# A change to a kernel

A Trainium2 kernel in raw Bass. Each change is traced through the code before it is run; then its result is given, and at the end why.

## The inputs

From the reference program:

~~~python
D_MODEL = 1024
BATCH = 1
SEQ = 256
DEPTH = 2
PLE_DIM = 256
MLA_HEADS = 8
MLA_NOPE = 64
MLA_ROPE = 32
MLA_V = 64
MLA_QK = MLA_NOPE + MLA_ROPE
MLA_Q_LORA = 384
MLA_KV_LORA = 128
ROPE_THETA = 10000.0
Q_BLOCK = 128
FNET_GROUPS = 4
GQA_Q_HEADS = 8
GQA_KV_HEADS = 2
GQA_GROUP = GQA_Q_HEADS // GQA_KV_HEADS
GQA_HEAD_DIM = 64
WINDOW = 128
WIN_BLOCK = 128
FFN_DIM = -(-8 * D_MODEL // (3 * 256)) * 256
RMS_EPS = 1e-6
IN_SPLITS = (MLA_Q_LORA, MLA_KV_LORA, MLA_ROPE,
             GQA_Q_HEADS * GQA_HEAD_DIM, GQA_KV_HEADS * GQA_HEAD_DIM, GQA_KV_HEADS * GQA_HEAD_DIM,
             D_MODEL, D_MODEL, D_MODEL)
IN_COLS = sum(IN_SPLITS)
N_HEADS = 16
HEAD_DIM = 64
ATTN_DIM = N_HEADS * HEAD_DIM
ROT_DIM = HEAD_DIM // 4
ROPE_THETA_2 = 500000.0
D_FF = 2816
FFN_RESIDUAL_WEIGHT = 0.5
N_A_LAYERS = DEPTH // 2
N_B_LAYERS = DEPTH - N_A_LAYERS
DILATION_PAIRS = ((128, 1), (512, 4), (2048, 16))
MOBA_BLOCK = 256
MOBA_TOPK = 3
MOBA_Q_CHUNK = 32
def setup_inputs(seed=0):
    out = dict(first_inputs(seed))
    for name, value in second_inputs(seed + 1).items():
        if name != "x":
            out[name + "_2"] = value
    return out
def setup_inputs(seed=0):
    import zlib
    import numpy as np
    out = dict(_drawn_inputs(seed))
    spreads = {}
    factors = {'mla_q_norm': 3.635,
     'gqa_sink': 5.743,
     'ffn1_norm_2': 8.0,
     'mix_norm_2': 8.0,
     'ffn2_norm_2': 8.0,
     'kv_norm_2': 8.0,
     'final_norm_2': 2.727}
    for name, (base, spread) in spreads.items():
        noise = np.random.default_rng([zlib.crc32(name.encode()), seed]).standard_normal(out[name].shape)
        drawn = base * np.exp(spread * noise) if base else spread * noise
        out[name] = __import__('jax').numpy.asarray(drawn.astype(out[name].dtype))
    for name, factor in factors.items():
        out[name] = (out[name] * factor).astype(out[name].dtype)
    return out
~~~

## The kernel

This version passes the check below. Parts that the changes do not touch are left out, as marked.

~~~python
import math
from collections import namedtuple
from contextlib import ExitStack
import numpy as np
import concourse.bass as bass
from concourse import mybir
P = 128
S = 256
T = S // P
D = 1024
DT = D // P
DEPTH = 2
PLE = 256
EPS = 1e-6
H1 = 8
NOPE, ROPE, VD = 64, 32, 64
QK = NOPE + ROPE
Q_LORA, KV_LORA = 384, 128
LORA = Q_LORA + KV_LORA
G_HD, G_KV = 64, 2
# ... lines 21 to 34 left out
SLOTS = 3
UW = 2048
# ... lines 37 to 56 left out
HF_Z, HF_UQ, HF_UKV, HF_F, HF_GB, HF_BB, HF_GA, HF_BA, HF_GC, HF_BC, HF_OUT, HF_PROJ, HF_DOWN, HF_PG = (
# ... lines 58 to 85 left out
BY_DMA = ("landed", "gain_in", "aux_in")
PER_LAYER = dict(
    landed=32 * UNITS1 // SLOTS, hi=UNITS1, lo=UNITS1,
    half_done=len(HALF1), turn_done=len(TURN1), score_done=2 * H1, gu_done=2 * NCH, pair_done=H1,
    half_hi=3 * FGROUPS, mirror_hi=FGROUPS, mirror_lo=FGROUPS, turn_hi=TURN_HI1.count("1"), pair_hi=H1,
# ... lines 91 to 98 stand in the diff
        PER_LAYER[f"{_c}_read_{_e}"] = _one.count(_e)
PER_CHUNK = dict(landed=32, hi=3, lo=3, used=2, gu_done=2, gu_read_v=2, silu=1, inner_hi=1, inner_lo=1,
                 times=2, low_half=2)
def unit_ends():
# ... lines 103 to 118 left out
    one += [("half_done", HF_UQ + 2), ("half_done", HF_UQ + 4), ("half_done", HF_UKV + 2)]
# ... lines 120 to 135 left out
class Ready:
    def __init__(self, before=None, amid=None, rest=None, seam=False, rows_first=False, in_parts=None):
        self.before = before or (lambda t, kt: None)
        self.amid = amid or (lambda t, kt: None)
        self.rest = rest or (lambda t, kt: None)
# ... lines 141 to 149 left out
    def at(self, name, n):
        key = {"landed": "landed", "gain_in": "gain_in"}.get(name.rstrip("0123456789"), name)
        per = PER_LAYER[key]
        if self.layer is None:
            v = DEPTH * per + n
        elif n >= 0:
            v = self.layer * per + n
        else:
            assert DEPTH == 2
            v = self.layer * (per + n)
        if self.chunk is not None:
            v = v + self.chunk * PER_CHUNK[key]
        return v if key in BY_DMA else v + BASE
# ... lines 163 to 181 left out
def two_blocks(nc, A, out):
    ctx = ExitStack()
    with ctx:
# ... lines 185 to 189 left out
        raw = sb("raw", [P, SLOTS, UW])
        whi = sb("whi", [P, SLOTS, UW], F32R)
        wlo = sb("wlo", [P, SLOTS, UW], F32R)
        xs = sb("xs", [P, T, D])
        h = sb("h", [P, T * D])
        both = sb("act", [P, DT, 2, S], F32R)
# ... lines 196 to 206 left out
        mask = sb("mask", [P, T, S])
        alibi = sb("alibi", [P, 2, T, S])
# ... lines 209 to 214 left out
        cs1 = sb("cs1", [P, 2, T, ROPE // 2])
        angles = sb("angles", [P, 2, T, ROPE // 2])
# ... lines 217 to 222 left out
        freq = sb("freq", [P, ROPE // 2])
        block1 = ExitStack()
        with block1:
            def b1(name, shape, dt=F32):
                return block1.enter_context(nc.sbuf_tensor(name, shape, dt))
            kfull = under("kfull", [P, T, H1, QK])
# ... lines 229 to 257 left out
            qT2 = b2("qT2", [P, H2 // 2, S])
            kT2 = b2("kT2", [P, H2 // 2, S])
            o2_hi = b2("o2_hi", [P, DT, S], F32R)
            o2_lo = b2("o2_lo", [P, DT, S], F32R)
        ps = ctx.enter_context(nc.psum_tensor("ps", [P, 8, 512], F32))
# ... lines 263 to 268 stand in the diff
        df = dist_at[:, 2 * S:4 * S].rearrange("p (t n) -> p t n", t=T)
        def scale_places(w):
            flat = q2[:, 0, :] if w.layer is None else dist_at
            return (flat[:, 0:S], flat[:, S:2 * S].rearrange("p (t n) -> p t n", t=T),
                    flat[:, 2 * S:4 * S].rearrange("p (j n) -> p j n", j=CH // P))
        sems = {}
        def sem(name):
            if name not in sems:
                sems[name] = ctx.enter_context(nc.semaphore(name))
            return sems[name]
        counted = [sem(name) for name in PER_LAYER if name not in BY_DMA]
        landed = [sem(f"landed{s}") for s in range(SLOTS)]
        s_in = {n: sem(f"in_{n}") for n in ("x0", "x1", "gain", "pos", "const", "mask", "out", "out_r")}
# ... lines 282 to 301 left out
        def u_view(buf, u, kts, cols):
            return buf[:, u % SLOTS, 0:kts * cols].rearrange("p (k n) -> p k n", k=kts)
        def unit_words(u):
            if u < U_UQ:
                c = u // 2
                return 4 * (Z_CUTS[c + 1] - Z_CUTS[c])
            if u < U_UKV:
                return 3 * (H1 * QK // 2)
            return {U_UKV: 1024, U_DFT: 2 * 3 * FCOLS}.get(u, UW)
        @blk.sync
        def _(sp):
            w = Place()
            def load(u, parts):
                sp.wait_ge(sem("lo"), w.at("lo", u - SLOTS + 1))
                assert len(parts) == 2
                for dst, src in parts:
                    sp.dma_start(dst, src).then_inc(landed[u % SLOTS], 16)
# ... lines 319 to 321 left out
            def wide(u, name, li, k0, n0=0):
                v = u_view(raw, u, 2, D)
                load(u, [(v[:, k:k + 1, :], block(name, li, k0 + k, 1, n0, D)) for k in range(2)])
            def ffn_units(u, names, li):
                wg, wu, wd = names
                def gu(u, k0, n0):
                    v = raw[:, u % SLOTS, :].rearrange("p (k g n) -> p k g n", k=4, g=2)
# ... lines 329 to 436 left out
        def _(pe):
# ... lines 438 to 444 left out
            def unit_there(u):
                pe.wait_ge(sem("lo"), w.at("lo", u + 1))
            def unit_hi_there(u):
                pe.wait_ge(sem("hi"), w.at("hi", u + 1))
# ... lines 449 to 480 left out
            def low_weights_there(u, ready):
                if ready.in_parts == u:
                    pe.wait_ge(sem("out_lo"), w.at("out_lo", 1))
# ... lines 484 to 509 left out
            def rows(k, name, n, src=None, ahead=AHEAD_TWO, first_turned=False, rows_first=False, in_parts=None):
# ... lines 511 to 531 left out
                def rest(t, kt):
                    if kt % 4 == 0:
                        was_read("turn", k + 2 * t + kt // 4)
# ... lines 535 to 552 left out
                                last.then_inc(sem("half_done"), 1)
                            elif t == T - 1:
                                last.then_inc(sem("used"), 1)
            def ffn(u, gu, tn, hf, ready, between=None, by_columns=False):
# ... lines 557 to 627 left out
                def down_by_columns(u, tn):
                    hi, lo = tail[:, 0], tail[:, 1]
                    vh, vl = u_view(whi, u, 2, D), u_view(wlo, u, 2, D)
                    was_read("turn", tn + 1)
                    for n, done in ((0, s_end_left), (1, sem("half_done"))):
                        cols = slice(n * 512, (n + 1) * 512)
                        product([([ps[:, 6 + n, :]], hi[:, k, P:S], lo[:, k, P:S],
                                  [vh[:, k, cols]], [vl[:, k, cols]]) for k in range(2)],
                                False, True).then_inc(done, 1)
                def down(u, c, tiles=range(T), between=None):
                    unit_there(u)
                    start, stop = c == 0, c == NCH - 1
                    hi, lo = (tail[:, 0], tail[:, 1]) if stop else (hid_hi, hid_lo)
# ... lines 641 to 655 left out
                            last.then_inc(sem("half_done"), 1)
# ... lines 657 to 684 left out
            def head(i, sc, tn, q, k, v, causal):
# ... lines 686 to 697 left out
                def turn_probs():
# ... lines 699 to 703 left out
                    pe.wait_ge(sem("probs"), w.at("probs", sc + 1))
# ... lines 705 to 771 left out
            def layer1():
                ready = rows(TN_MIX, "h_ready", 0, ahead=AHEAD_ONE, first_turned=True, rows_first=True)[0]
                for c in range(3):
                    cols = Z_CUTS[c + 1] - Z_CUTS[c]
                    for t in range(T):
# ... lines 777 to 784 left out
                        for j in range(2):
                            u = U_Z + 2 * c + j
                            vh, vl = u_view(whi, u, 4, cols), u_view(wlo, u, 4, cols)
# ... lines 788 to 794 left out
                        last.then_inc(sem("half_done"), 1)
                cols = H1 * QK // 2
                for j in range(2):
                    u = U_UQ + j
                    unit_there(u)
                    vh, vl = u_view(whi, u, 3, cols), u_view(wlo, u, 3, cols)
                    for t in range(T):
                        free_before("half", HF_UQ + 2 * j + t)
# ... lines 803 to 807 left out
                        last.then_inc(sem("half_done"), 1)
# ... lines 809 to 812 left out
                def turn_grouped_keys():
                    pe.wait_ge(sem("kc_ready"), w.at("kc_ready", 1))
                    for t in range(T):
                        turn(TN_KC + t, lambda j: (zs[:, t, Z_KC:Z_KC + P], kswap[:, t, :])[j], 2)
                unit_there(U_UKV)
# ... lines 818 to 823 stand in the diff
                                     [vl[:, 0, n * 512:(n + 1) * 512] for n in range(2)])], True, True)
                    last.then_inc(sem("half_done"), 1)
                dh, dl = u_view(whi, U_DFT, 2, 3 * FCOLS), u_view(wlo, U_DFT, 2, 3 * FCOLS)
                def over_width(g, between=None):
                    for t in range(T):
# ... lines 829 to 835 left out
                        last.then_inc(sem("half_done"), 1)
                def over_tokens(g):
# ... lines 838 to 845 left out
                    for t in range(T):
                        for part, c0 in ((0, FCOLS), (1, 2 * FCOLS)):
                            a = part * P
# ... lines 849 to 854 left out
                    last.then_inc(sem("half_done"), 1)
                unit_there(U_DFT)
                over_width(0)
                pe.wait_ge(sem("q_ready"), w.at("q_ready", 2))
                for e in range(4):
                    g, t = e // 2, e % 2
                    turn(TN_Q + e, lambda j: hq[:, t, 4 * g + j, :], 4, QK, e)
                pe.wait_ge(sem("k_ready"), w.at("k_ready", 1))
                was_read("half", HF_UKV + 1)
                pe.wait_ge(sem("kv_late"), w.at("kv_late", 1))
                for e in range(4):
                    g, t = e // 2, e % 2
                    was_read("turn", TN_Q + e)
                    turn(TN_K + e, lambda j: kfull[:, t, 4 * g + j, :], 4, QK, e)
# ... lines 869 to 871 left out
                for i in range(H1):
                    heads.append(head(i, i, TN_HEAD + i, halves2(qT[0:QK, i, :]), kT[0:QK, i, :],
                                      v1[:, :, i, :], False))
                for i in range(H1):
                    n, odd = i // (H1 // G_KV), i % 2
                    part = slice(G_HD * odd, G_HD * (odd + 1))
                    heads.append(head(i, H1 + i, TN_HEAD + H1 + i, halves2(qcT[part, i // 2, :]),
                                      kcT[part, 0 if n == odd else 1, :],
                                      vc[:, :, n * G_HD:(n + 1) * G_HD], False))
                def half_job(i, hi, lo, tiles=range(T)):
                    u, c, j = U_GATE_B + i, i // 2, i % 2
                    unit_there(u)
                    vh, vl = u_view(whi, u, 4, D // 2), u_view(wlo, u, 4, D // 2)
# ... lines 885 to 892 left out
                            last.then_inc(sem("half_done"), 1)
# ... lines 894 to 937 left out
                    last.then_inc(sem("half_done"), 1)
# ... lines 939 to 999 left out
            def heads_here(sc):
                nonlocal tn
                heads = []
                for i in range(H2):
                    part = slice(HD2 * (i % 2), HD2 * (i % 2 + 1))
# ... lines 1005 to 1022 left out
                    last.then_inc(sem("half_done"), 1)
# ... lines 1024 to 1040 left out
                        last.then_inc(sem("half_done"), 1)
# ... lines 1042 to 1072 left out
                last_block(last, pair, 0, 1).then_inc(sem("half_done"), 1)
# ... lines 1074 to 1076 left out
                last_block(last, pair, 1, 1).then_inc(sem("half_done"), 1)
# ... lines 1078 to 1115 left out
        def _(act):
            w = Place()
            done = [0]
            def split(n, halves=False, ended=False):
                for _ in range(n):
                    u = done[0]
                    if w.layer is None and u == len(ENDS2):
                        return
                    act.wait_ge(landed[u % SLOTS], w.at(f"landed{u % SLOTS}", 32 * (u // SLOTS + 1)))
                    if not at_start:
                        name, k = w.end_of(u - SLOTS)
                        act.wait_ge(sem(name), w.at(name, k))
                    words = unit_words(u) if w.layer is not None else UW
                    in_two = halves or (w.layer is not None and UNITS1 <= u < UNITS1 + 2)
                    half = words // 2 if in_two else 0
                    if in_two:
                        nc.scalar.activation(whi[:, u % SLOTS, 0:half], raw[:, u % SLOTS, 0:half], ACT.Copy)\
                            .then_inc(s_split_half if ended else sem("first_hi"), 1)
                    nc.scalar.activation(whi[:, u % SLOTS, half:words], raw[:, u % SLOTS, half:words], ACT.Copy)\
                        .then_inc(sem("hi"), 1)
                    done[0] += 1
# ... lines 1137 to 1150 left out
            def half_there(hf):
                act.wait_ge(sem("half_done"), w.at("half_done", hf + 1))
            def half_bank(hf, banks=1):
                return ps[:, 4 + 2 * (hf % 2):4 + 2 * (hf % 2) + banks, :].rearrange("p b n -> p (b n)")
            def square(n, src, scale=None):
                words = src.shape[-1]
# ... lines 1157 to 1162 left out
            def ffn(gu, tn, norm, between=None):
# ... lines 1164 to 1194 left out
                with act.Fori(0, COLUMNS) as i:
# ... lines 1196 to 1202 left out
                    name, k = w.end_of(done[0] - SLOTS)
# ... lines 1204 to 1207 left out
                done[0] += 3 * (COLUMNS - 1)
# ... lines 1209 to 1216 left out
            def exps(i, scale=None, sink_h=None, causal=False):
# ... lines 1218 to 1221 left out
                else:
                    act.wait_ge(sem("shift"), w.at("shift", i + 1))
# ... lines 1224 to 1231 left out
                last.then_inc(sem("expd" if scale is None else "score_read_a"), 1)
# ... lines 1233 to 1248 left out
            def layer1():
# ... lines 1250 to 1256 left out
                nc.scalar.activation(cs1[:, :, :, :], angles[:, :, :, :], ACT.Sin).then_inc(sem("trig"), 1)
                split(2)
                for t in range(T):
                    turned_hi(TN_C + t, co_hi[:, :, t * P:(t + 1) * P])
                split(2)
                cols = H1 * QK // 2
                for j in range(2):
                    for t in range(T):
                        half_there(HF_UQ + 2 * j + t)
                        nc.scalar.activation(h[:, t * 2 * cols + j * cols:t * 2 * cols + (j + 1) * cols],
                                             half_bank(HF_UQ + 2 * j + t)[:, 0:cols], ACT.Copy)\
                            .then_inc(sem("half_read_a"), 1)
                    if j == 0:
                        split(1)
                def split_part(c):
                    u = done[0]
                    if c == 0:
                        act.wait_ge(landed[u % SLOTS], w.at(f"landed{u % SLOTS}", 32 * (u // SLOTS + 1)))
                        name, k = w.end_of(u - SLOTS)
                        act.wait_ge(sem(name), w.at(name, k))
                    part = slice(c * unit_words(u) // 2, (c + 1) * unit_words(u) // 2)
                    ins = nc.scalar.activation(whi[:, u % SLOTS, part], raw[:, u % SLOTS, part], ACT.Copy)
                    if c == 1:
                        ins.then_inc(sem("hi"), 1)
                        done[0] += 1
                early = slice(0, H1 // 2)
                for t in range(T):
                    half_there(HF_UKV + t)
                    kv = half_bank(HF_UKV + t, 2).rearrange("p (h c) -> p h c", h=H1)
                    nc.scalar.activation(kfull[:, t, early, 0:NOPE], kv[:, early, 0:NOPE], ACT.Copy)
                    nc.scalar.activation(v1[:, t, early, :], kv[:, early, NOPE:NOPE + VD], ACT.Copy)\
                        .then_inc(sem("half_read_a"), 1)
                def width_hi(g):
                    for t in range(T):
                        hf = HF_F + 3 * g + t
                        half_there(hf)
                        nc.scalar.activation(fa_hi[:, t, 0:FCOLS], half_bank(hf)[:, 0:FCOLS], ACT.Identity,
                                             scale=scale_of(w, t))\
                            .then_inc(sem("half_hi"), 1)
                def tokens_hi(g):
                    hf = HF_F + 3 * g + 2
                    half_there(hf)
                    bank = half_bank(hf)
# ... lines 1300 to 1305 left out
                split_part(0)
                width_hi(0)
                for k, dst in ((TN_Q, qT), (TN_K, kT)):
                    if k == TN_K:
                        split_part(1)
                    for g in range(2):
                        turned_copy(k + 2 * g, dst[0:QK, 4 * g:4 * g + 4, 0:P], 4, QK, 2 * g)
                heads = 2 * H1
                def head_exps(i):
                    if i < H1:
                        exps(i, scale=float(QK) ** -0.5)
# ... lines 1317 to 1331 left out
                                                 ACT.Sigmoid, scale=scale_of(w, t)).then_inc(sem("half_read_a"), 1)
# ... lines 1333 to 1359 left out
                            .then_inc(sem("half_read_a"), 1)
# ... lines 1361 to 1373 left out
                    nc.scalar.activation(gate[:, t, :], src, ACT.Copy).then_inc(sem("half_read_a"), 1)
# ... lines 1375 to 1402 left out
                        .then_inc(sem("half_read_a"), 1)
# ... lines 1404 to 1427 left out
            for g, (there, n) in enumerate(((s_turned, 1), (sem("h_ready"), w.at("h_ready", 1)))):
# ... lines 1429 to 1480 left out
                        .then_inc(sem("half_read_a"), 1)
# ... lines 1482 to 1489 left out
                                     scale=scale_of(w, norm + t)).then_inc(sem("half_read_a"), 1)
# ... lines 1491 to 1565 left out
        def _(dve):
            w = Place()
            done = [0]
            links = [0]
            def link(ins):
                ins.then_inc(sem("v_link"), 1)
                links[0] += 1
                dve.wait_ge(sem("v_link"), w.at("v_link", links[0]))
            def split(n):
                for _ in range(n):
                    u = done[0]
                    if w.layer is None and u == len(ENDS2):
                        return
                    dve.wait_ge(sem("hi"), w.at("hi", u + 1))
                    words = unit_words(u) if w.layer is not None else UW
                    nc.vector.tensor_tensor(wlo[:, u % SLOTS, 0:words], raw[:, u % SLOTS, 0:words],
                                            whi[:, u % SLOTS, 0:words].bitcast(F32), ALU.subtract)\
                        .then_inc(sem("lo"), 1)
                    done[0] += 1
            def rest(dst, src, hi):
                return nc.vector.tensor_tensor(dst, src, hi.bitcast(F32), ALU.subtract)
# ... lines 1587 to 1603 left out
            def half_there(hf):
                dve.wait_ge(sem("half_done"), w.at("half_done", hf + 1))
            def half_bank(hf, banks=1):
                return ps[:, 4 + 2 * (hf % 2):4 + 2 * (hf % 2) + banks, :].rearrange("p b n -> p (b n)")
# ... lines 1608 to 1618 left out
            def ffn(gu, tn, norm, share, first=None, then=None):
# ... lines 1620 to 1636 left out
                def gate_columns():
                    add_low(1, hid, 0)
                    rows = scale_row.unsqueeze(1).to_broadcast([P, CH // P, S])
                    nc.vector.tensor_tensor(hid[:, :, :], hid[:, :, :], rows, ALU.mult).then_inc(sem("times"), 1)
# ... lines 1641 to 1645 left out
                def columns_lo():
                    dve.wait_ge(sem("inner_hi"), w.at("inner_hi", nth * COLUMNS + 1))
                    rest(hid_lo[:, :, :], hid[:, :, :], hid_hi[:, :, :]).then_inc(sem("inner_lo"), 1)
# ... lines 1649 to 1685 left out
            def shifts(i, add=None, scale=1.0, sink_h=None, causal=False):
                mx, nm, _, _, _ = soft_of(i)
                dve.wait_ge(sem("score_done"), w.at("score_done", i + 1))
                if add is None:
                    link(nc.vector.tensor_reduce(mx, ps[:, i % 2, :].rearrange("p (t n) -> p t n", t=T),
                                                 AX.X, ALU.max))
                    nc.vector.tensor_scalar(nm, mx, -scale, None, ALU.mult).then_inc(sem("shift"), 1)
# ... lines 1693 to 1714 left out
                nc.vector.tensor_scalar(nm, mx, sink[:, sink_h:sink_h + 1], -1.0, ALU.max, ALU.mult)\
                    .then_inc(sem("shift"), 1)
            def normalise(i, ready, with_sink=False, causal=False):
# ... lines 1718 to 1726 left out
                last.then_inc(sem("probs"), 1)
            def pair_lo(pair, dst, hi):
                dve.wait_ge(sem("pair_hi"), w.at("pair_hi", pair + 1))
                src = ps[:, 3 if w.layer is None else 5 + 2 * (pair % 2), 0:S]
                rest(dst, src, hi).then_inc(sem("pair_read_v"), 1)
            def residual(n, g, hf, t):
                scaled(n, g, ht[:, t, :], half_bank(hf, 2)).then_inc(sem("half_read_v"), 1)
# ... lines 1734 to 1737 left out
            def gained_half(n, g, hf, t, norm):
                dve.wait_ge(sem("squared"), w.at("squared", n + 1))
                dve.wait_ge(sem(f"gain_in{g % 2}"), w.at(f"gain_in{g % 2}", 16 * ((g + 1) // 2)))
                nc.vector.scalar_tensor_tensor(ht[:, t, :], half_bank(hf, 2), scale_of(w, norm), gains[:, g % 2, :],
                                               ALU.mult, ALU.mult).then_inc(sem("half_read_v"), 1)
            def add_inverse(n, hf, t):
# ... lines 1744 to 1746 left out
                nc.vector.scalar_tensor_tensor(xs[:, t, :], ht[:, t, :], stat[:, stat_of(w, n), 1:2], xs[:, t, :],
                                               ALU.mult, ALU.add).then_inc(sem("x_ready"), 1)
# ... lines 1749 to 1751 left out
            def layer1():
                nonlocal half_hi
                half_hi = 0
                def z_half(c, t):
                    hf = HF_Z + 2 * c + t
                    n0, cols = Z_CUTS[c], Z_CUTS[c + 1] - Z_CUTS[c]
                    half_there(hf)
                    if c == 0:
                        inverse_there(t)
                    nc.vector.tensor_scalar(zs[:, t, n0:n0 + cols], half_bank(hf, 2)[:, c % 2 * 512:c % 2 * 512 + cols],
                                            scale_of(w, t), None, ALU.mult)\
                        .then_inc(sem("half_read_v"), 1)
                def rotate_keys():
                    r = ROPE // 2
# ... lines 1766 to 1768 left out
                    dve.wait_ge(sem("trig"), w.at("trig", 1))
                    x, y = (zs[:, :, LORA + n * r:LORA + (n + 1) * r].unsqueeze(2) for n in range(2))
                    c, s = (cs1[:, n].unsqueeze(2).to_broadcast(shape) for n in range(2))
                    a, b, c_, d = (hid[:, 0, n * T * r:(n + 1) * T * r].rearrange("p (t h f) -> p t h f", t=T, h=1)
                                   for n in range(4))
                    nc.vector.tensor_tensor(a, x, c, ALU.mult)
                    nc.vector.tensor_tensor(b, y, s, ALU.mult)
                    nc.vector.tensor_tensor(c_, x, s, ALU.mult)
                    link(nc.vector.tensor_tensor(d, y, c, ALU.mult))
                    full = [P, T, H1, r]
                    nc.vector.tensor_tensor(kfull[:, :, :, NOPE:NOPE + r], a.to_broadcast(full),
                                            b.to_broadcast(full), ALU.subtract)
                    nc.vector.tensor_tensor(kfull[:, :, :, NOPE + r:QK], c_.to_broadcast(full),
                                            d.to_broadcast(full), ALU.add).then_inc(sem("k_ready"), 1)
# ... lines 1783 to 1794 left out
                z_half(2, 0)
                for t in range(T):
                    at = (slice(None), slice(None), slice(t * P, (t + 1) * P))
                    turned_lo(TN_C + t, co_lo[at], co_hi[at])
                split(1)
# ... lines 1800 to 1809 stand in the diff
                        half_hi += 1
                        dve.wait_ge(sem("half_hi"), w.at("half_hi", half_hi))
                        nc.vector.scalar_tensor_tensor(fa_lo[:, t, 0:FCOLS], half_bank(HF_F + 3 * g + t)[:, 0:FCOLS],
                                                       scale_of(w, t), fa_hi[:, t, 0:FCOLS].bitcast(F32),
                                                       ALU.mult, ALU.subtract)\
                            .then_inc(sem("half_read_v"), 1)
                def tokens_lo(g):
# ... lines 1817 to 1819 left out
                    bank = half_bank(HF_F + 3 * g + 2)
                    rest(four_lo[:, 2 * g + 1, :], bank[:, S:0:-1], four_hi[:, 2 * g + 1, :])\
                        .then_inc(sem("mirror_lo"), 1)
                    rest(four_lo[:, 2 * g, :], bank[:, 0:S], four_hi[:, 2 * g, :])
                    dve.wait_ge(sem("mirror_lo"), w.at("mirror_lo", g + 1))
                    rest(four_lo[0:1, 2 * g + 1, :], bank[0:1, S:2 * S], four_hi[0:1, 2 * g + 1, :])\
                        .then_inc(sem("half_read_v"), 1)
                late_heads = slice(H1 // 2, H1)
                for t in range(T):
                    half_there(HF_UKV + t)
                    kv = half_bank(HF_UKV + t, 2).rearrange("p (h c) -> p h c", h=H1)
                    nc.vector.tensor_copy(kfull[:, t, late_heads, 0:NOPE], kv[:, late_heads, 0:NOPE])
                    last = nc.vector.tensor_copy(v1[:, t, late_heads, :], kv[:, late_heads, NOPE:NOPE + VD])
                last.then_inc(sem("kv_late"), 1)
                width_lo(0)
                for k, dst in ((TN_Q, qT), (TN_K, kT)):
                    for g in range(2):
# ... lines 1837 to 1851 stand in the diff
                def head_shifts(i):
                    if i < H1:
                        shifts(i, scale=float(QK) ** -0.5)
                    elif i < heads - 1:
                        if i == H1:
                            dve.wait_ge(sem("aux_in"), w.at("aux_in", 16))
# ... lines 1858 to 1863 stand in the diff
                    if i in (2, 3):
                        split_part(i - 2)
                    if late[0]:
                        split(1)
                        late[0] = False
                    if i < heads:
                        normalise(i, ("score_read_a", i + 1) if i < H1 else ("expd", i - H1 + 1), i >= H1)
                def other(x):
# ... lines 1872 to 1878 left out
                    for c, t in {5: ((0, 0), (0, 1)), 7: ((1, 0),), 8: ((1, 1),)}.get(x, ()):
                        hf = HF_BB + 2 * c + t
                        half_there(hf)
                        n0 = c * (D // 2)
                        times_gate(ht, t, n0, n0 + D // 2, HF_GB + 2 * c + t, half_bank(hf))
# ... lines 1884 to 1886 left out
                def times_gate(dst, t, n0, n1, gate_hf, src):
                    _, name, k = w.read("half", gate_hf)
                    dve.wait_ge(sem(name), w.at(name, k))
                    nc.vector.tensor_tensor(dst[:, t, n0:n1], gate[:, t, n0:n1], src, ALU.mult)\
# ... lines 1891 to 1893 left out
                for s in range(heads + 1):
                    head_shifts(s + 1)
                    if s >= 1 and s % 2 == 0:
                        pair = (s - 1) // 2
                        k = pair % (H1 // 2)
                        hi, lo = (co_hi, co_lo) if pair < H1 // 2 else (oc_hi, oc_lo)
                        pair_lo(pair, lo[:, k, :], hi[:, k, :])
# ... lines 1901 to 1905 left out
                def add_branch(t, gate_hf, hf, ready):
                    half_there(hf)
                    times_gate(gate, t, 0, D, gate_hf, half_bank(hf, 2))
# ... lines 1909 to 1917 left out
                for t in range(T):
                    at = (slice(None), slice(None), slice(t * P, (t + 1) * P))
# ... lines 1920 to 1922 left out
                assert done[0] == U_OUT + 1
                dve.wait_ge(sem("hi"), w.at("hi", U_OUT + 2))
                kept = [(slice(None), (U_OUT + 1) % SLOTS, slice(c * UW // 2, (c + 1) * UW // 2)) for c in range(2)]
                rest(wlo[kept[0]], raw[kept[0]], whi[kept[0]]).then_inc(sem("out_lo"), 1)
                add_branch(1, HF_GC + 1, HF_BC + 1, "h_ready")
                rest(wlo[kept[1]], raw[kept[1]], whi[kept[1]]).then_inc(sem("lo"), 1)
# ... lines 1929 to 1948 left out
                def times_next(t):
                    dve.wait_ge(sem("x_ready"), w.at("x_ready", 3 + t))
                    gained(6, xg[:, t, :], xs[:, t, :]).then_inc(sem("v_link"), 1)
# ... lines 1952 to 1957 left out
                def embed_rows(t):
                    dve.wait_ge(sem("e_ready"), w.at("e_ready", t + 1))
                    nc.vector.tensor_tensor(eg[:, t, :], eb[:, t, :], row_next[:, :], ALU.mult)\
                        .then_inc(sem("v_link"), 1)
                    links[0] += 1
                def next_row(n, t):
                    dve.wait_ge(sem("v_link"), w.at("v_link", links[0]))
                    inverse_there(n)
                    nc.vector.scalar_tensor_tensor(ht[:, t, :], eg[:, t, :], stat[:, stat_of(w, n), 1:2], xg[:, t, :],
                                                   ALU.mult, ALU.add).then_inc(sem("h_ready"), 1)
# ... lines 1968 to 1976 left out
                nc.vector.tensor_tensor(row_next[:, :], gains[:, 0, :], gains[:, 1, :], ALU.mult)\
                    .then_inc(sem("v_link"), 1)
# ... lines 1979 to 1981 left out
                dve.wait_ge(sem("v_link"), w.at("v_link", links[0]))
# ... lines 1983 to 2001 left out
            for g, done_part in enumerate((s_turned, sem("h_ready"))):
# ... lines 2003 to 2011 left out
            def first_lo(u):
# ... lines 2013 to 2016 left out
                last.then_inc(sem("lo"), 1)
# ... lines 2018 to 2023 left out
            nc.vector.tensor_tensor(ht[:, 1, :], xs[:, 1, :], first_row, ALU.mult).then_inc(sem("h_ready"), 1)
            turned_rows_lo(TN_MIX, 1)
            n_parts = [0]
            def parts(ins):
                ins.then_inc(s_parts, 1)
# ... lines 2029 to 2055 left out
            def add_tile(t, scale):
# ... lines 2057 to 2060 left out
                else:
                    nc.vector.scalar_tensor_tensor(xs[:, t, :], half_bank(hf + t, 2), fold[:, t:t + 1], xs[:, t, :],
                                                   ALU.mult, ALU.add).then_inc(sem("half_read_v"), 1)
# ... lines 2064 to 2080 left out
            def split_half(c):
# ... lines 2082 to 2085 left out
                    dve.wait_ge(sem("hi"), w.at("hi", u + 1))
                cols = slice(c * UW // 2, (c + 1) * UW // 2)
                ins = nc.vector.tensor_tensor(wlo[:, u % SLOTS, cols], raw[:, u % SLOTS, cols],
                                              whi[:, u % SLOTS, cols].bitcast(F32), ALU.subtract)
                if c == 1:
                    ins.then_inc(sem("lo"), 1)
# ... lines 2092 to 2121 left out
            def attend(sc, mask_n):
                nonlocal tn
                dve.wait_ge(s_in["mask"], 16 * mask_n)
# ... lines 2125 to 2174 left out
            for c, there in ((0, s_end_left), (1, None)):
                cols = slice(c * 512, (c + 1) * 512)
                if there is None:
                    half_there(hf + 1)
                else:
                    dve.wait_ge(there, 1)
                nc.vector.scalar_tensor_tensor(xs[:, 1, cols], ps[:, 6 + c, :], fold[:, 1:2], xs[:, 1, cols],
                                               ALU.mult, ALU.add).then_inc(s_end_added, 1)
                dve.wait_ge(s_end_added, c + 1)
                nc.vector.tensor_tensor(ht[:, 1, cols], xs[:, 1, cols], gains[:, g % 2, cols], ALU.mult)\
# ... lines 2185 to 2187 left out
            nc.vector.tensor_scalar(ht[:, 1, 0:512], ht[:, 1, 0:512], stat[:, stat_of(w, n + 1), 1:2], None, ALU.mult)\
                .then_inc(sem("result"), 1)
        @blk.gpsimd
        def _(pool):
            w = Place()
            links = [0]
            def link(ins):
                ins.then_inc(sem("g_link"), 1)
                links[0] += 1
                pool.wait_ge(sem("g_link"), w.at("g_link", links[0]))
            def inverse(n):
                pool.wait_ge(sem("squared"), w.at("squared", n + 1))
                c = stat_of(w, n)
                link(nc.gpsimd.tensor_tensor(stat[:, c, 1:2], stat[:, c, 0:1], eps[:, :], ALU.add))
                nc.gpsimd.tensor_tensor(stat[:, c, 1:2], stat[:, c, 1:2], half_pow[:, :], ALU.pow)\
                    .then_inc(sem("inverse"), 1)
            def load_gain(row, slot, after=None):
                if after is not None:
# ... lines 2206 to 2223 stand in the diff
                for t in range(tiles):
                    nc.gpsimd.tensor_tensor(dst[0][:, t], a[:, t], b[:, t], ALU.subtract)
                    last = nc.gpsimd.tensor_tensor(dst[1][:, t], c_[:, t], d[:, t], ALU.add)
                last.then_inc(sem(ready), 1)
            def distances():
                n_parts = [PART_STEPS]
                def parts(ins):
                    ins.then_inc(s_parts, 1)
                    n_parts[0] += 1
                pool.wait_ge(s_parts, PART_STEPS)
                for t in range(T):
                    parts(nc.gpsimd.tensor_scalar(mask[:, t, :], kf[:, 0, :], posf[:, 1, t:t + 1], 4096.0,
                                                  ALU.subtract, ALU.mult))
                    parts(nc.gpsimd.tensor_scalar(df[:, t, :], kf[:, 1, :], posf[:, 2, t:t + 1], None, ALU.subtract))
                pool.wait_ge(s_parts, n_parts[0])
                for t in range(T):
                    parts(nc.gpsimd.tensor_tensor(mask[:, t, :], df[:, t, :], mask[:, t, :], ALU.add))
                pool.wait_ge(s_parts, n_parts[0])
                assert n_parts[0] == DISTANCE_STEPS
            def future_far():
                setup(nc.gpsimd.affine_select(out=mask[:, 0, :], in_=mask[:, 0, :], compare_op=ALU.is_ge, fill=BIG,
                                              base=P, pattern=[[-1, S]], channel_multiplier=1))
                setup(nc.gpsimd.affine_select(out=mask[:, 1, :], in_=mask[:, 1, :], compare_op=ALU.is_ge, fill=BIG,
                                              base=0, pattern=[[1, S]], channel_multiplier=-1))
            def layer1(li):
# ... lines 2249 to 2259 left out
                nc.gpsimd.tensor_copy(vc[:, :, :], zs[:, :, Z_VC:Z_SMALL])
                nc.gpsimd.tensor_copy(kswap[:, :, 0:G_HD], zs[:, :, Z_KC + G_HD:Z_VC])
                nc.gpsimd.tensor_copy(kswap[:, :, G_HD:2 * G_HD], zs[:, :, Z_KC:Z_KC + G_HD])\
                    .then_inc(sem("kc_ready"), 1)
# ... lines 2264 to 2274 stand in the diff
                    future_far()
                for i in range(H1):
                    if i >= 2:
                        pool.wait_ge(sem("score_read_v"), w.at("score_read_v", i - 1))
                    nc.gpsimd.tensor_tensor(alibi[:, i % 2], mask[:, :, :],
                                            slopes[:, i:i + 1].unsqueeze(2).to_broadcast([P, T, S]),
                                            ALU.mult).then_inc(sem("alibi"), 1)
# ... lines 2282 to 2296 left out
            def setup(ins):
                ins.then_inc(s_setup_g, 1)
# ... lines 2299 to 2314 left out
            def table(ins):
                ins.then_inc(s_setup, 1)
# ... lines 2317 to 2319 left out
            words = T * (ROPE // 2)
            angle, turns_, near, whole = (hid[:, 0, n * words:(n + 1) * words].rearrange("p (t f) -> p t f", t=T)
                                   for n in range(4))
            table(nc.gpsimd.tensor_copy(posf[:, 0, :], posq[:, :]))
            for t in range(T):
                table(nc.gpsimd.tensor_scalar(angle[:, t, :], freq[:, :], posf[:, 0, t:t + 1], None, ALU.mult))
# ... lines 2326 to 2330 left out
            for which in range(2):
                quarter = 0.25 if which == 0 else 0.0
                table(nc.gpsimd.tensor_scalar(turns_, angle, 1.0 / two_pi, quarter, ALU.mult, ALU.add))
# ... lines 2334 to 2361 left out
            def rotate_heads(buf, ready, after, n_ready):
                v = buf[:, :, :].rearrange("p t (h c) -> p t h c", h=H2)
                for t in range(T):
                    one = slice(t, t + 1)
                    pool.wait_ge(sem("half_read_a"), w.at("half_read_a", after - T + t + 1))
                    halves = (v[:, one, :, 0:ROT // 2], v[:, one, :, ROT // 2:ROT])
                    rotate(halves, halves, cs2[:, 0, one], cs2[:, 1, one], H2, ROT // 2, ready)
                    pool.wait_ge(sem(ready), w.at(ready, T * (n_ready - 1) + t + 1))
            def load_mask(k):
                pool.dma_start(mask[:, :, :], A["masks"][k, :, :].rearrange("(t p) n -> p t n", p=P))\
                    .then_inc(s_in["mask"], 16)
            pool.wait_ge(s_in["const"], 16)
            pool.wait_ge(sem("alibi"), w.at("alibi", 0))
# ... lines 2375 to 2403 left out
    half = ROPE // 2
    freq1 = (np.float32(THETA1) ** (-np.arange(half, dtype=np.float32) / np.float32(half)))
    freq1 = freq1.astype(np.float32).reshape(1, half)
    half = ROT // 2
# ... lines 2408 to 2455 left out
~~~

## The check

Each version is built for the chip and then run in the instruction-level simulator with its race detector on. The run must end, and the outputs must be finite and agree with the reference within bounds. A version can fail by a data race, a semaphore race, a deadlock, NaN or inf, wrong values, a read of memory that it has not written, or a refusal by the build. The simulator fills memory that was never written with NaN and refuses most reads of bytes that still belong to an earlier tile.

## Change 1, to the kernel above

~~~diff
--- before.py
+++ after.py
@@ -91,8 +91,8 @@
     first_hi=2, mask_abs=1, squared=14, inverse=14, gain_in=48, aux_in=32, silu=2 * T + COLUMNS,
     inner_hi=COLUMNS, inner_lo=COLUMNS, times=2 * COLUMNS, low_half=2 * COLUMNS, spread=T,
     h_ready=6, c_ready=2, x_ready=6, e_ready=2, merged=2,
-    out_lo=1, q_ready=2, k_ready=1, kv_late=1, kc_ready=1, shift=2 * H1, expd=H1, probs=2 * H1, alibi=H1,
-    v_link=40, g_link=16, trig=1,
+    out_lo=1, q_ready=2, k_ready=1, kv_late=1, q_products=T, kc_ready=1, shift=2 * H1, expd=H1, probs=2 * H1, alibi=H1,
+    v_link=40, g_link=15, trig=1,
 )
 for _c, (_one, _) in CLASSES.items():
     for _e in SPIN:
@@ -263,6 +263,8 @@
         hq = h[:, 0:T * H1 * QK].rearrange("p (t h c) -> p t h c", t=T, h=H1)
         ht = h[:, :].rearrange("p (t n) -> p t n", t=T)
         junk = prob[:, :, :, :].rearrange("p a t n -> p (a t n)")
+        flat_alibi = alibi[:, :, :, :].rearrange("p a t n -> p (a t n)")
+        late_products = 4 * T * (H1 // 2) * (ROPE // 2)
         dist_at = alibi[:, :, :, :].rearrange("p a t n -> p (a t n)")
         ki = dist_at[:, 0:2 * S].bitcast(I32).rearrange("p (a n) -> p a n", a=2)
         kf = probT[:, :, :, :].rearrange("p a t n -> p (a t n)")[:, 0:2 * S].rearrange("p (a n) -> p a n", a=2)
@@ -818,6 +820,7 @@
                 vh, vl = u_view(whi, U_UKV, 1, D), u_view(wlo, U_UKV, 1, D)
                 for t in range(T):
                     free_before("half", HF_UKV + t)
+                    pe.wait_ge(sem("q_products"), w.at("q_products", t + 1))
                     last = product([([ps[:, 4 + 2 * t + n, :] for n in range(2)],
                                      co_hi[:, 3, t * P:(t + 1) * P], co_lo[:, 3, t * P:(t + 1) * P],
                                      [vh[:, 0, n * 512:(n + 1) * 512] for n in range(2)],
@@ -1800,10 +1803,33 @@
                 z_half(2, 1)
                 split(1)
                 rotate_keys()
+                def query_products(t):
+                    r, nh = ROPE // 2, H1 // 2
+                    half_there(HF_UQ + 2 + t)
+                    q = half_bank(HF_UQ + 2 + t)[:, 0:nh * QK].rearrange("p (h c) -> p h c", h=nh)
+                    x, y = q[:, :, NOPE:NOPE + r], q[:, :, NOPE + r:QK]
+                    c, s = (cs1[:, n, t, :].unsqueeze(1).to_broadcast([P, nh, r]) for n in range(2))
+                    for k, (a, b) in enumerate(((x, c), (y, s), (x, s), (y, c))):
+                        at = late_products + (k * T + t) * nh * r
+                        dst = flat_alibi[:, at:at + nh * r].rearrange("p (h c) -> p h c", h=nh)
+                        last = nc.vector.tensor_tensor(dst, a, b, ALU.mult)
+                    last.then_inc(sem("q_products"), 1)
+                def split_part(c):
+                    u = done[0]
+                    dve.wait_ge(sem("hi"), w.at("hi", u + 1))
+                    half = unit_words(u) // 2
+                    part = (slice(None), u % SLOTS, slice(c * half, (c + 1) * half))
+                    ins = rest(wlo[part], raw[part], whi[part])
+                    if c == 1:
+                        ins.then_inc(sem("lo"), 1)
+                        done[0] += 1
+                def absolute_distances():
+                    nc.vector.scalar_tensor_tensor(mask[:, :, :], mask[:, :, :], -1.0, mask[:, :, :],
+                                                   ALU.mult, ALU.max).then_inc(sem("mask_abs"), 1)
                 dve.wait_ge(s_parts, DISTANCE_STEPS)
-                nc.vector.scalar_tensor_tensor(mask[:, :, :], mask[:, :, :], -1.0, mask[:, :, :], ALU.mult, ALU.max)\
-                    .then_inc(sem("mask_abs"), 1)
-                split(1)
+                for t in range(T):
+                    query_products(t)
+                    split_part(t)
                 def width_lo(g):
                     nonlocal half_hi
                     for t in range(T):
@@ -1837,15 +1863,6 @@
                         turned_copy(k + 2 * g + 1, dst[0:QK, 4 * g:4 * g + 4, P:S], 4, QK, 2 * g + 1)
                 heads = 2 * H1
                 late = [False]
-                def split_part(c):
-                    u = done[0]
-                    dve.wait_ge(sem("hi"), w.at("hi", u + 1))
-                    half = unit_words(u) // 2
-                    part = (slice(None), u % SLOTS, slice(c * half, (c + 1) * half))
-                    ins = rest(wlo[part], raw[part], whi[part])
-                    if c == 1:
-                        ins.then_inc(sem("lo"), 1)
-                        done[0] += 1
                 def grouped_shifts(i):
                     dve.wait_ge(sem("alibi"), w.at("alibi", i - H1 + 1))
                     shifts(i, add=alibi[:, i % 2], scale=float(G_HD) ** -0.5, sink_h=i - H1)
@@ -1858,6 +1875,8 @@
                         grouped_shifts(i)
                         if i == heads - 2:
                             grouped_shifts(i + 1)
+                    if i == 0:
+                        absolute_distances()
                     if i == 1:
                         for t in range(T):
                             turned_copy(TN_KC + t, kcT[:, :, t * P:(t + 1) * P], 2)
@@ -2206,18 +2225,21 @@
                     pool.wait_ge(sem(after[0]), w.at(*after))
                 pool.dma_start(gains[:, slot, :], A["gains"][bass.ds(row, 1), :].partition_broadcast(P)
                                .rearrange("p a n -> p (a n)")).then_inc(sem(f"gain_in{slot}"), 16)
-            def rotate(src, dst, c, s, n_heads, half, ready, at=0):
+            def rotate(src, dst, c, s, n_heads, half, ready, at=0, multiplied=None):
                 tiles = src[0].shape[1]
                 words = tiles * n_heads * half
-                flat = alibi[:, :, :, :].rearrange("p a t n -> p (a t n)")[:, at:at + 4 * words]
+                flat = flat_alibi[:, at:at + 4 * words]
                 prod = [flat[:, k * words:(k + 1) * words].rearrange("p (t h c) -> p t h c", t=tiles, h=n_heads)
                         for k in range(4)]
                 shape = [P, tiles, n_heads, half]
                 cb = c.unsqueeze(2).to_broadcast(shape)
                 sb_ = s.unsqueeze(2).to_broadcast(shape)
-                for k, (x, y) in enumerate(((src[0], cb), (src[1], sb_), (src[0], sb_), (src[1], cb))):
-                    last = nc.gpsimd.tensor_tensor(prod[k], x, y, ALU.mult)
-                link(last)
+                if multiplied is not None:
+                    multiplied()
+                else:
+                    for k, (x, y) in enumerate(((src[0], cb), (src[1], sb_), (src[0], sb_), (src[1], cb))):
+                        last = nc.gpsimd.tensor_tensor(prod[k], x, y, ALU.mult)
+                    link(last)
                 a, b, c_, d = prod
                 if dst[0].shape[2] != n_heads:
                     a, b, c_, d = (q.to_broadcast(list(dst[0].shape)) for q in prod)
@@ -2264,11 +2286,13 @@
                 r = ROPE // 2
                 pool.wait_ge(sem("trig"), w.at("trig", 1))
                 nh = H1 // 2
+                def products_there():
+                    pool.wait_ge(sem("q_products"), w.at("q_products", T))
                 for j in range(2):
                     pool.wait_ge(sem("half_read_a"), w.at("half_read_a", 2 * j + 2))
                     some = slice(j * nh, (j + 1) * nh)
                     halves = (hq[:, :, some, NOPE:NOPE + r], hq[:, :, some, NOPE + r:QK])
-                    rotate(halves, halves, cs1[:, 0], cs1[:, 1], nh, r, "q_ready", 4 * j * T * nh * r)
+                    rotate(halves, halves, cs1[:, 0], cs1[:, 1], nh, r, "q_ready", j * late_products, products_there if j else None)
                 pool.wait_ge(sem("q_ready"), w.at("q_ready", 2))
                 pool.wait_ge(sem("mask_abs"), w.at("mask_abs", 1))
                 if li == 0:
~~~

### Trace

1. Hunks in order.
- PER_LAYER: new `q_products=T` (2); `g_link` 16 to 15.
- New names `flat_alibi` (2·T·S = 1024 words) and `late_products` = 4·2·4·16 = 512.
- PE: a wait on `q_products` at t+1 before each UKV product into banks `4+2*t+n`.
- DVE: new `query_products(t)` reads `half_bank(HF_UQ+2+t)` and `cs1`, writes `flat_alibi`. `split_part` moves up, and `split(1)` becomes `split_part(0)` and `split_part(1)`. The abs of `mask` becomes `absolute_distances`. The `s_parts` wait stays.
- DVE: the old `split_part` definition is removed.
- DVE: `absolute_distances()` is called in `head_shifts` at `i == 0`.
- Pool `rotate`: new `multiplied` replaces the four products and `link`.
- Pool layer1: j=1 waits for `q_products` at T.

2. Indices and counts. Writes start at `512 + (k*2+t)*64`: k=0,t=0 gives 512; k=1,t=1 gives 704; k=3,t=1 gives 960..1024, inside 1024 words. Pool at j=1 has `words` = 2·4·16 = 128 and `prod[k]` = 512+128k+64t, the same layout. The old offset 4·j·2·4·16 is also 512j. One `link` per layer disappears, so `g_link` 15 agrees. `q_products` gets two increments per layer from one engine. `lo` is still incremented once, at c == 1. Each new `tensor_tensor` has one PSUM input and one SBUF input in fp32, which is legal.

3. Is `i == 0` reached? The printed loop calls `head_shifts(s + 1)` for s from 0, so i runs from 1. A call with 0 would lie in lines 1891 to 1893, which are left out. PE needs `probs` for head 0 and ACT waits on `shift` at i+1, and `shift` counts 2·H1 = 16. The loop gives i = 1..7 (7 increments), i = 8..13 (6) and i = 14 (2), a total of 15. The sixteenth, for i = 0, must come from `shifts(0, ...)` somewhere in unprinted code; its form cannot be seen. If it is `head_shifts(0)`, `mask_abs` arrives before Pool's `alibi` is needed at i = 8.

4. Which unit does the new `split_part` handle? From `unit_words`, U_UQ = 6 (three c, two units each), U_UKV = 8, and U_DFT presumably 9. On ACT: `split(2)`, the TN_C copies, `split(2)`, `split(1)` at j == 0, then `split_part(0)` after the UKV copies. `unit_ends` lists ("half_done", HF_UQ+2), (HF_UQ+4), (HF_UKV+2) as the ends of units 6, 7 and 8. ACT's split of u waits for the end of u−3. The `split(1)` after j == 0 fits u = 9, whose predecessor 6 ends at HF_UQ+2, exactly the j = 0 halves. ACT's `split_part` after the UKV copies is then u = 10. Counting back, the earlier `split(2)` calls cover units 5,6 and 7,8.

On DVE, the `split_part(i-2)` at i = 2,3 matches ACT's `split_part`, unit 10. The replaced `split(1)` is therefore unit 9. The two `split(1)` calls around `z_half(2, 1)` are units 7 and 8.

5. Does DVE wait on PE in a cycle? `query_products(0)` waits for `half_done` at HF_UQ+3, which needs unit 7 `lo`, issued earlier on DVE. PE's UKV t=0 needs `lo` of unit 8 (earlier on DVE) and `q_products` 1. `split_part(0)` waits for `hi` of unit 9, which ACT gives after j = 0. `query_products(1)` needs HF_UQ+4, which PE issues before UKV. By this numbering every wait is met by earlier work, and `unit_there(U_DFT)` follows `split_part(1)`.

`free_before` for UQ halves may wait on DVE reads of z halves. `z_half(2, 1)` precedes the new code, so that closes too.

6. PE write against the new DVE read. UKV t writes banks 4,5 (t=0) and 6,7 (t=1). ACT reads them as `half_bank(HF_UKV + t, 2)`, so HF_UKV is even. HF_UKV = HF_UQ+4, so HF_UQ is even, and `half_bank(HF_UQ+2+t)` is bank 4 for t=0 and bank 6 for t=1. The PE wait at t+1 covers the reader of the same bank. The increment sits on the last of four reads in DVE's in-order queue, so the write-after-read is closed by the new PE wait.

7. Who else touches bank 4 after `half_done` reaches HF_UQ+3? ACT runs `half_there(HF_UQ + 2 * j + t)` at j=1, t=0, followed by `activation(h[...], half_bank(HF_UQ + 2*j + t)[:, 0:cols], ACT.Copy)`, reading bank 4, columns 0:384, all partitions. DVE's `query_products(0)` waits only on the same `half_done` value and reads bank 4, columns inside 0:384. No semaphore links the two: DVE does not wait on `half_read_a`, and ACT does not wait on `q_products`. The same holds for bank 6 at t=1.

The Trainium skill, "PSUM — Partial Sum Buffer", states that a ScalarE read and a VectorE read of one bank and quadrant at the same time raise the collision error, reads against reads included.

8. Does the existing code already pair readers this way? At UKV, ACT reads heads 0..3 and DVE reads `late_heads`, both after `half_there(HF_UKV + t)`. The view is two banks with 128 columns per head, so heads 0..3 are columns 0:512 (the first bank) and heads 4..7 are the second bank. Those readers are in different banks. `width_lo` waits on `half_hi` before reading ACT's bank. The existing code thus keeps the two engines apart per bank, and the new reads break that separation. This is an unordered ACT/DVE access to one PSUM bank.

9. SBUF side of `flat_alibi[512:1024]`. This range is `df` = `dist_at[:, 2*S:4*S]`, read by Pool in `distances`. DVE waits for `s_parts` at `DISTANCE_STEPS` before the products, which closes it. Pool j=0 uses words 0:512, which are disjoint. In the next layer, `scale_places` uses `dist_at` in the FFN; its last users lie in lines left out. Pool's later `alibi[:, i % 2]` writes follow the waits on `q_ready` 2 and `mask_abs`.

Pool j=1 writes `hq` after `half_read_a` 4 and `q_products` 2, so ACT's copy cannot overwrite the rotation. `cs1` is covered by the `trig` wait in `rotate_keys`, earlier on DVE.

10. Values. ACT's copy to `h` is unscaled, so the PSUM values equal `hq`. The order (x·c, y·s, x·s, y·c) matches `rotate`. The moved abs on `mask` still follows the `s_parts` wait in DVE order and precedes Pool's `future_far`.

11. Weighing. Counts, indices and waits close by printed lines, with the caveat of step 3, where a missing `head_shifts(0)` would hang later. The earlier finding is step 7: ACT's copy and DVE's four products read banks 4 and 6, released by the same `half_done` value with nothing between them. That pair is unordered on every schedule and comes in layer 0, before any head. The forecast is a PSUM bank conflict reported as a data race.

Verdict before the run: it fails with a data race (chance of passing: 22 in 100).

### Result

The version failed with a data race.

~~~text
PsumBankConflict: PSUM bank conflict (core 0): Activation READ(ps) and the earlier DVE READ(ps) both use PSUM bank 4, partitions 0-31, and nothing orders them: the earlier instruction is DVE instruction #46 and engine Activation is only synchronized with DVE instructions through #35.
Prior Instruction I-10063 : DVE TensorTensor out=[dt.float32@alibi_set+896:[[1024, 128], [1, 64]]] in=[dt.float32@ps_set+2128:[[4096, 128], [96, 4], [1, 16]], dt.float32@cs1_set:[[64, 128], [0, 4], [1, 16]]] op=AluOpType.mult  update:S[q_products]++1
Current Instruction I-8241 : ACT Activation wait:S[half_done]>=R[Activation_tmp_8238] out=[dt.float32@h_set+384:[[2048, 128], [1, 384]]] in=[dt.float32@ps_set+2048:[[4096, 128], [1, 384]], 0, 1, 0] func=ActivationFunctionType.Copy  update:S[half_read_a]++1
~~~

## Trying a fix

Step 7 found it: DVE #46, the last product of `query_products(0)` (`alibi` word 896), and ACT's copy to `h` word 384 (j=1, t=0) share bank 4. DVE must wait for `half_read_a` at 3+t: ACT's four copies count 1 to 4. The same line covers bank 6.

~~~diff
--- before.py
+++ after.py
@@ -1807,4 +1807,5 @@
                     r, nh = ROPE // 2, H1 // 2
                     half_there(HF_UQ + 2 + t)
+                    dve.wait_ge(sem("half_read_a"), w.at("half_read_a", 3 + t))
                     q = half_bank(HF_UQ + 2 + t)[:, 0:nh * QK].rearrange("p (h c) -> p h c", h=nh)
                     x, y = q[:, :, NOPE:NOPE + r], q[:, :, NOPE + r:QK]
~~~

Each DVE read now follows ACT's copy from the same bank, and the PE's `q_products` wait keeps the next write to that bank behind both. ACT's copies need only the `half_done` values and earlier splits, so no cycle appears. No count changes. The wait also orders DVE after ACT's earlier work before it writes `flat_alibi`. What remains is a fault in left-out lines, such as the call for head 0 that must reach `absolute_distances`. Chance of passing: 85 in 100.

The patched version passed the check.

The pass confirms that the wait removes the reported conflict and deadlocks nothing in the simulator; the patched version was not run on a chip. It cures the fault: each bank's readers now run in turn, giving up the overlap of ACT's copy with DVE's products from the same bank. The forecast's "need only the `half_done` values and earlier splits" omits the `turned_hi` calls ahead in ACT's queue. Untried: reading `hq` behind the same wait.

## Why change 1 failed

What protected these halves before the change was the lack of a second engine: in the passing kernel ACT's copy was their only printed reader. The wait on `half_done` orders each reader after TensorE and says nothing of the two readers.

The deciding rule is the one from the Trainium skill, "PSUM — Partial Sum Buffer", stated in step 7. On a chip an overlap gives status 1004, and the page says that colliding readers mostly get wrong data, so the harm is real whenever the timing overlaps (not run).

The trace in hindsight. Step 7 decided the case. Step 6's even HF_UQ and step 2's offsets are borne out by the addresses in the message.

Steps 3, 4, 5 and 9 rested on left-out lines: the call for i = 0, the unit numbering, `free_before`, and the last users of `dist_at`. The patched version keeps `absolute_distances()` under `if i == 0` and ends, so the hang feared in step 3 is absent. It also keeps the PE wait on `q_products`, which bears out step 5's claim that this wait closes no cycle, even with one more wait on DVE. The `flat_alibi` writes of step 9 pass in the simulator. The bank 6 pair at t=1 was not reported in the run; the same line covers it.

To carry over. When a change adds a VectorE or ScalarE access to a PSUM bank and 32-partition quadrant that another engine also accesses, check that semaphore waits order the two, reads against reads included. For two readers, a shared wait on the matmul's completion and a wait by TensorE before its next write leave them free to overlap.
